# A change to a kernel

A Trainium2 kernel in Tile for eight cores. Each change is traced through the code before it is run; then its result is given, and at the end why.

## The inputs

From the reference program:

~~~python
D_MODEL = 1024
BATCH = 1
SEQ = 256
DEPTH = 2
HEAD_DIM = 64
D_MIX = D_MODEL
RET_HEADS = D_MIX // 4 // HEAD_DIM
RET_W = RET_HEADS * HEAD_DIM
SWA_HEADS = D_MIX // 2 // HEAD_DIM
SWA_KV_HEADS = 2
SWA_GROUP = SWA_HEADS // SWA_KV_HEADS
SWA_W = SWA_HEADS * HEAD_DIM
SWA_KV_W = SWA_KV_HEADS * HEAD_DIM
CONV_CH = D_MIX - RET_W - SWA_W
CONV_GROUPS = 4
CONV_GROUP_DIM = CONV_CH // CONV_GROUPS
CONV_WIDTH = 31
WINDOW = 128
BLOCK = 128
RET_CHUNK = 128
ROPE_THETA = 500000.0
ROPE_DIM = HEAD_DIM // 4
RET_ROPE_THETA = 10000.0
D_FF = 256 * ((8 * D_MODEL // 3 + 255) // 256)
N_EXPERTS = 8
TOP_K = 2
D_FF_EXPERT = 7 * D_MODEL // 2
EPS = 1e-6
NEG_INF = -1e30
N_DENSE = (DEPTH + 1) // 2
N_MOE = DEPTH // 2
D_IN = 4 * RET_W + SWA_W + 2 * SWA_KV_W + 2 * CONV_CH
SPLITS = [RET_W, 2 * RET_W, 3 * RET_W, 4 * RET_W, 4 * RET_W + SWA_W,
          4 * RET_W + SWA_W + SWA_KV_W, 4 * RET_W + SWA_W + 2 * SWA_KV_W]
_drawn_inputs = setup_float32
def setup_float32(seed: int = 0) -> dict:
    key = jax.random.key(0)
    ks = jax.random.split(key, 24)
    f32 = jnp.float32
    def nrm(k, shape, scale):
        return jax.random.normal(k, shape, f32) * scale
    return {
        "x": nrm(ks[0], (BATCH, SEQ, D_MODEL), 1.0),
        "norm_mix_g": 1.0 + nrm(ks[1], (DEPTH, D_MODEL), 0.02),
        "w_in": nrm(ks[2], (DEPTH, D_MODEL, D_IN), D_MODEL ** -0.5),
        "ret_gn_g": 1.0 + nrm(ks[3], (DEPTH, RET_W), 0.02),
        "attn_sinks": nrm(ks[4], (DEPTH, SWA_HEADS), 0.5),
        "conv_dw_w": nrm(ks[5], (DEPTH, CONV_WIDTH, CONV_CH), CONV_WIDTH ** -0.5),
        "conv_dw_b": nrm(ks[6], (DEPTH, CONV_CH), 0.02),
        "conv_ln_g": 1.0 + nrm(ks[7], (DEPTH, CONV_CH), 0.02),
        "conv_ln_b": nrm(ks[8], (DEPTH, CONV_CH), 0.02),
        "conv_pw_w": nrm(ks[9], (DEPTH, CONV_GROUPS, CONV_GROUP_DIM, CONV_GROUP_DIM), CONV_GROUP_DIM ** -0.5),
        "w_out": nrm(ks[10], (DEPTH, D_MIX, D_MODEL), D_MIX ** -0.5),
        "norm_ffn_g": 1.0 + nrm(ks[11], (DEPTH, D_MODEL), 0.02),
        "ffn_w_gate": nrm(ks[12], (N_DENSE, D_MODEL, D_FF), D_MODEL ** -0.5),
        "ffn_w_up": nrm(ks[13], (N_DENSE, D_MODEL, D_FF), D_MODEL ** -0.5),
        "ffn_w_down": nrm(ks[14], (N_DENSE, D_FF, D_MODEL), D_FF ** -0.5),
        "moe_router": nrm(ks[15], (N_MOE, D_MODEL, N_EXPERTS), D_MODEL ** -0.5),
        "moe_w_gate": nrm(ks[16], (N_MOE, N_EXPERTS, D_MODEL, D_FF_EXPERT), D_MODEL ** -0.5),
        "moe_w_up": nrm(ks[17], (N_MOE, N_EXPERTS, D_MODEL, D_FF_EXPERT), D_MODEL ** -0.5),
        "moe_w_down": nrm(ks[18], (N_MOE, N_EXPERTS, D_FF_EXPERT, D_MODEL), D_FF_EXPERT ** -0.5),
        "final_norm_g": 1.0 + nrm(ks[19], (D_MODEL,), 0.02),
    }
def setup_float32(seed=0):
    import zlib
    import numpy as np
    out = dict(_drawn_inputs(seed))
    spreads = {}
    factors = {'ret_gn_g': 13.156,
     'attn_sinks': 8.801,
     'conv_ln_b': 3.444,
     'final_norm_g': 22.808,
     'conv_dw_b': 2.795,
     'conv_ln_g': 4.72,
     'norm_ffn_g': 3.585}
    for name, (base, spread) in spreads.items():
        noise = np.random.default_rng([zlib.crc32(name.encode()), seed]).standard_normal(out[name].shape)
        drawn = base * np.exp(spread * noise) if base else spread * noise
        out[name] = __import__('jax').numpy.asarray(drawn.astype(out[name].dtype))
    for name, factor in factors.items():
        out[name] = (out[name] * factor).astype(out[name].dtype)
    return out
def setup_inputs():
    return {k: jnp.asarray(v).astype(jnp.bfloat16) for k, v in setup_float32(0).items()}
~~~

## The kernel

This version passes the check below. Parts that the changes do not touch are left out, as marked.

~~~python
import numpy as np
import concourse.bass as bass
from concourse import mybir
BF = mybir.dt.bfloat16
F32 = mybir.dt.float32
F16 = mybir.dt.float16
ALU = mybir.AluOpType
ACT = mybir.ActivationFunctionType
AX = mybir.AxisListType
CORES = ("core_a", "core_b", "hbm")
GROUPS = [list(range(8))]
WARM = 9
EPS = 1e-6
DH = 64
FFL = 352
FE = 3584
def input_shard_spec():
    return {
        "moe_w_gate": (None, CORES, None, None),
        "moe_w_up": (None, CORES, None, None),
        "moe_w_down": (None, CORES, None, None),
        "ffn_w_gate": (None, None, CORES),
        "ffn_w_up": (None, None, CORES),
        "ffn_w_down": (None, CORES, None),
    }
def _rope(theta, rot, half):
    inv = 1.0 / (theta ** (np.arange(half, dtype=np.float64) / half))
    ang = np.arange(256, dtype=np.float64)[None, :] * inv[:, None]
    c = np.ones((DH, 256))
    s = np.zeros((DH, 256))
    c[:half], c[half:rot] = np.cos(ang), np.cos(ang)
    s[:half], s[half:rot] = -np.sin(ang), np.sin(ang)
    return c, s
def _constants():
    cr, sr = _rope(10000.0, 64, 32)
    cs, ss = _rope(500000.0, 16, 8)
    cos = np.concatenate([cr, cs], 0)
    sin = np.concatenate([sr, ss], 0)
    perm = np.zeros((128, 128))
# ... lines 40 to 43 left out
    decay = np.zeros((4, 128, 256))
# ... lines 45 to 47 left out
        decay[h] = np.where(rel >= 0, np.exp(np.maximum(rel, 0) * lg) / 8, 0.0)
# ... lines 49 to 63 left out
    decay = np.concatenate([decay, decay[:, :, :128]], 2)
    return bfc.astype(mybir.dt.np(BF)), rot.astype(np.float32), decay.astype(np.float32)
def kernel(tc, ins, outs):
# ... lines 67 to 72 left out
    eid_d = nc.inline_tensor(np.arange(8, dtype=np.float32).reshape(8, 1), name="c_eid")
    pid = nc.sync.partition_id()
# ... lines 75 to 80 left out
    with es:
        const = es.enter_context(tc.sbuf_pool(name="const", bufs=1))
        big = es.enter_context(tc.sbuf_pool(name="big", bufs=1))
        keep = es.enter_context(tc.sbuf_pool(name="keep", bufs=1))
        psum = es.enter_context(tc.psum_pool(name="psum", bufs=8))
        early = ExitStack()
        work = two = early.enter_context(tc.sbuf_pool(name="early", bufs=1))
        def bank(shape, dt=F32, name="bank"):
            return psum.tile(shape, dt, tag="bank", name=name)
        def after(dma, gate):
            tc.add_manual_dep(dma.ins, gate.ins.name, mybir.DependencyInfo(mybir.DependencyClass.Sync, mybir.DependencyReason.DATA), reason="load pacing")
        def order(later, first):
            tc.add_manual_dep(later.ins, first.ins.name, mybir.DependencyInfo(mybir.DependencyClass.NoSync, mybir.DependencyReason.DATA), reason="issue order")
        NB = bfc_np.shape[1]
        permf = const.tile([128, 128], F32, name="permf")
        cb = const.tile([128, NB], BF, name="cb")
        rot = const.tile([128, 512], F32, name="rot")
        decay = const.tile([128, 384], F32, name="decay")
        xin = work.tile([128, 2, 1024], BF, name="xin")
        xv = ins["x"][0].rearrange("(n p) d -> p n d", p=128)
        nc.sync.dma_start(out=xin[:, 0, :], in_=xv[:, 0, :])
        nc.scalar.dma_start(out=cb[:, 0:128], in_=bfc_d[:, 0:128])
        nc.sync.dma_start(out=xin[:, 1, :], in_=xv[:, 1, :])
        g8 = const.tile([8, 128], BF, name="g8")
        nc.scalar.dma_start(out=g8[:], in_=ins["norm_mix_g"][0].rearrange("(k p) -> k p", p=128))
        def load_win(l, gate=None):
            w = two.tile([128, 8, 480], BF, name="win", bufs=2)
            src = ins["w_in"][l].rearrange("(k p) c -> p k c", p=128)
            with nc.allow_non_contiguous_dma(reason="column shards"):
                def put(o, n, off):
                    d = nc.sync.dma_start(out=w[:, :, o:o + n], in_=src[:, :, bass.ds(off, n)])
                    if gate is not None:
                        after(d, gate)
                put(416, 32, pid * 32 + 1792)
                put(448, 32, pid * 32 + 2048)
                put(0, 64, head * 64)
                put(64, 64, pid * 64 + 1024)
                put(128, 64, head * 64 + 256)
                put(192, 64, kvh * 64 + 1536)
                put(320, 64, kvh * 64 + 1664)
                put(256, 32, pid * 32 + 512)
                put(288, 32, (pid + 1 - par * 2) * 32 + 512)
                put(384, 32, pid * 32 + 768)
            return w
        win = [load_win(0), None]
# ... lines 126 to 128 left out
        xsh = work.tile([128, 2, 128], BF, name="xsh")
        ident = cb[:, 0:128]
        perm = cb[:, 128:256]
# ... lines 132 to 139 left out
        onesf = const.tile([128, 128], F32, name="onesf")
        nc.vector.memset(onesf[:], 1.0)
        wz = const.tile([128, 256], BF, name="wz")
        nc.vector.memset(wz[:], 0.0)
        wps = bank([128, 256], name="warm")
        for _ in range(16):
            nc.tensor.matmul(wps[:], lhsT=wz[:, 0:128], rhs=wz[:], start=True, stop=True)
        identf = const.tile([128, 128], F32, name="identf")
        nc.vector.tensor_copy(identf[:], ident)
        id16 = const.tile([128, 128], F16, name="id16")
        nc.vector.tensor_copy(id16[:], ident)
        perm16 = const.tile([128, 128], F16, name="perm16")
        nc.vector.tensor_copy(perm16[:], perm)
        nc.vector.tensor_copy(permf[:], perm)
        mhalf = const.tile([128, 8], F32, name="mhalf")
        nc.vector.memset(mhalf[:], -0.5)
        def load_small(l, gate=None, pgate=None):
            p = {}
            def ld(eng, **kw):
                d = eng.dma_start(**kw)
                t = gate if eng is nc.sync else pgate
                if t is not None:
                    after(d, t)
            p["wcat"] = two.tile([128, 1024], F16, name="wcat", bufs=2)
            p["wst"] = two.tile([96, 1024], BF, name="wst")
            p["wo_cv"] = two.tile([64, 1024], BF, name="wo_cv", bufs=1)
            p["pw"] = two.tile([32, 64], BF, name="pw", bufs=2)
            p["dww"] = two.tile([31, 32], BF, name="dww", bufs=2)
            p["dwb"] = two.tile([1, 32], BF, name="dwb", bufs=2)
            p["par1"] = two.tile([128, 4], BF, name="par1", bufs=2)
            p["sk"] = two.tile([128, 1], BF, name="sk", bufs=2)
            nc.vector.memset(p["par1"][:], 0.0)
            with nc.allow_non_contiguous_dma(reason="small parameters"):
                g = nc.gpsimd
                ld(g, out=p["dww"][:], in_=ins["conv_dw_w"][l, :, bass.ds(gid * 32, 32)])
                ld(g, out=p["dwb"][:], in_=ins["conv_dw_b"][l:l + 1, bass.ds(gid * 32, 32)])
                ld(g, out=p["sk"][:], in_=ins["attn_sinks"][l:l + 1, bass.ds(gid, 1)].to_broadcast([128, 1]))
                ld(g, out=p["pw"][:], in_=ins["conv_pw_w"][l].rearrange("g c d -> (g c) d")[bass.ds(gid * 32, 32), :])
                ld(g, out=p["par1"][64:96, 0:1], in_=ins["ret_gn_g"][l, bass.ds(gid * 32, 32)].unsqueeze(1))
                ld(g, out=p["par1"][96:128, 1:2], in_=ins["conv_ln_g"][l, bass.ds(gid * 32, 32)].unsqueeze(1))
                ld(g, out=p["par1"][96:128, 2:3], in_=ins["conv_ln_b"][l, bass.ds(gid * 32, 32)].unsqueeze(1))
                ld(nc.sync, out=p["wst"][0:64, :], in_=ins["w_out"][l, bass.ds(pid * 64 + 256, 64), :])
                ld(nc.sync, out=p["wst"][64:96, :], in_=ins["w_out"][l, bass.ds(pid * 32, 32), :])
                ld(nc.sync, out=p["wo_cv"][:], in_=ins["w_out"][l, bass.ds(head * 64 + 768, 64), :])
            return p
        def prep_small(p, gate):
            order_ = []
            dw4 = two.tile([31, 4, 32], BF, name="dw4", bufs=2)
            order_.append(nc.vector.tensor_copy(dw4[:], p["dww"][:].unsqueeze(1).to_broadcast([31, 4, 32])))
            p["par"] = two.tile([128, 4], F32, name="par", bufs=2)
            p["parh"] = two.tile([128, 4], F32, name="parh", bufs=2)
            p["sink"] = two.tile([128, 1], F32, name="sink", bufs=2)
            p["nsink"] = two.tile([128, 1], F32, name="nsink", bufs=2)
            ps = bank([128, 32], name="dwp")
            p["dwp"] = nc.tensor.matmul(ps[:], lhsT=dw4[:].rearrange("p j c -> p (j c)"), rhs=rev[0:31, :], start=True, stop=True)
            w3 = two.tile([128, 32], F32, name="w3", bufs=2)
            nc.vector.tensor_tensor(w3[:], ps[:], jmask, op=ALU.mult)
            wv = two.tile([128, 8], F32, name="wv", bufs=2)
            nc.vector.tensor_reduce(wv[:], w3[:].rearrange("p (q j) -> p q j", j=4), axis=AX.X, op=ALU.add)
            p["dg"] = two.tile([128, 8, 32], F16, name="dg", bufs=2)
            nc.vector.tensor_tensor(p["dg"][:], wv[:].unsqueeze(2).to_broadcast([128, 8, 32]), seli.unsqueeze(1).to_broadcast([128, 8, 32]), op=ALU.mult)
            order_.append(nc.vector.tensor_copy(p["par"][:], p["par1"][:]))
            order_.append(nc.vector.tensor_scalar(p["parh"][:], p["par1"][:], 0.5, None, op0=ALU.mult))
            order_.append(nc.vector.tensor_copy(p["sink"][:], p["sk"][:]))
            order_.append(nc.vector.tensor_scalar(p["nsink"][:], p["sk"][:], -1.0, None, op0=ALU.mult))
            for o in order_:
                order(o, gate)
        def prep_wcat(p):
            nc.gpsimd.tensor_copy(p["wcat"][0:96, :], p["wst"][:])
            pt = bank([64, 32], BF, name="pwt")
            nc.tensor.transpose(pt[:], p["pw"][:], ident[0:32, 0:32])
            pwT = two.tile([64, 32], BF, name="pwT", bufs=2)
            nc.vector.tensor_copy(pwT[:], pt[:])
            for hh in range(2):
                pf = bank([128, 512], name="pwf")
                p["pf"] = nc.tensor.matmul(pf[96:128, :], lhsT=pwT[:], rhs=p["wo_cv"][:, hh * 512:(hh + 1) * 512], start=True, stop=True)
                nc.scalar.activation(p["wcat"][96:128, hh * 512:(hh + 1) * 512], pf[96:128, :], ACT.Copy, scale=0.5)
        def gcol(src):
            t = const.tile([128, 1], BF, name="gc%d" % len(gcols))
            tf = const.tile([128, 1], F32, name="gf%d" % len(gcols))
            with nc.allow_non_contiguous_dma(reason="gain column"):
                nc.sync.dma_start(out=t[:], in_=src.unsqueeze(1))
            nc.vector.tensor_copy(tf[:], t[:])
            gcols.append(tf)
            return tf
        gcols = []
        def rstd_chain(ssq):
            ms = keep.tile([128, 2], F32, name="ms")
            nc.vector.tensor_scalar(ms[:], ssq, 1.0 / 1024, EPS, op0=ALU.mult, op1=ALU.add)
            r = keep.tile([128, 2], F32, name="rstd")
            i = nc.gpsimd.tensor_tensor(r[:], ms[:], mhalf[:, 0:2], op=ALU.pow)
            return r, i
        def rstd_bcast(r):
            dg = two.tile([128, 2, 128], F32, name="rdiag")
            for n in range(2):
                nc.vector.tensor_scalar(dg[:, n, :], identf[:], r[:, n:n + 1], None, op0=ALU.mult)
            ps = bank([128, 256], name="rb")
            nc.tensor.matmul(ps[:], lhsT=onesf[:], rhs=dg[:].rearrange("p n t -> p (n t)"), start=True, stop=True)
            rb = two.tile([128, 256], F32, name="rbs")
            nc.scalar.copy(rb[:], ps[:])
            return ps, rb
        def mixer(l, hT, r, p, lo=None):
            w = win[l]
            parts = [hT] if lo is None else [hT, lo]
            HP = F16 if lo is None else F32
            zc = bank([64, 256], name="zc")
# ... lines 246 to 248 left out
            for a in range(2):
                for k in range(8):
                    nc.tensor.matmul(zq[a][:], lhsT=w[:, k, a * 128:(a + 1) * 128], rhs=hT[:, k, :], start=(k == 0), stop=(lo is None and k == 7))
                if a == 0 and lo is None:
                    rbp, rb = rstd_bcast(r)
            if lo is not None:
                prep_small(p, last)
                for a in range(2):
                    for k in range(8):
                        i = nc.tensor.matmul(zq[a][:], lhsT=w[:, k, a * 128:(a + 1) * 128], rhs=lo[:, k, :], start=False, stop=(k == 7))
                        if a + k == 0:
                            order(i, p["dwp"])
                    if a == 0:
                        rbp, rb = rstd_bcast(r)
            zv = [bank([128, 160], name="zv%d" % n) for n in range(2)]
            for n in range(2):
                for i, h in enumerate(parts):
                    for k in range(8):
                        vend = nc.tensor.matmul(zv[n][:], lhsT=h[:, k, n * 128:(n + 1) * 128], rhs=w[:, k, 256:416], start=(i + k == 0), stop=(h is parts[-1] and k == 7))
                if n == 0:
                    vend0 = vend
            cosr = two.tile([128, 256], F32, name="cosr", tag="cosr")
            sinr = two.tile([128, 256], F32, name="sinr", tag="sinr")
            cga = two.tile([64, 256], F32, name="cga")
            cth = two.tile([32, 256], F32, name="cth")
            hs = two.tile([128, 288], F16, name="hs")
            nc.gpsimd.memset(hs[:, 0:36], 0.0)
            nc.vector.tensor_tensor(cga[:], zc[:], rb[0:64, :], op=ALU.mult)
            nc.scalar.activation(cth[:], cga[32:64, :], ACT.Tanh, scale=0.5)
            nc.vector.scalar_tensor_tensor(hs[0:32, 32:288], cth[:], 1.0, cga[0:32, :], op0=ALU.add, op1=ALU.mult)
            for j in range(1, 4):
                (nc.gpsimd if j == 3 else nc.vector).tensor_copy(hs[32 * j:32 * j + 32, 32 + j:288], hs[0:32, 32:288 - j])
            nc.vector.tensor_tensor(sinr[:], rbp[:], sin, op=ALU.mult)
            nc.vector.tensor_tensor(cosr[:], rbp[:], cos, op=ALU.mult)
            t1 = two.tile([128, 512], HP, name="t1_%d" % l, tag="t1")
            t2 = two.tile([128, 512], HP, name="t2_%d" % l, tag="t2")
            qk = two.tile([128, 512], HP, name="qk_%d" % l, tag="qk")
            for a in range(2):
# ... lines 287 to 290 left out
                if lo is None:
                    i = nc.tensor.matmul(qp[:], lhsT=perm16[:], rhs=t2[:, c], start=True, stop=False)
                    order(i, vend)
                    nc.tensor.matmul(qp[:], lhsT=id16[:], rhs=t1[:, c], start=False, stop=True)
                    nc.scalar.copy(qk[:, c], qp[:])
                else:
                    i = nc.tensor.matmul(qp[:], lhsT=permf[:], rhs=t2[:, c], start=True, stop=True)
                    order(i, vend0)
                    nc.vector.tensor_tensor(qk[:, c], t1[:, c], qp[:], op=ALU.add)
            cps = bank([128, 2, 32], name="cps")
            for n in range(2):
                nc.tensor.matmul(cps[:, n, :], lhsT=ones[0:1, :], rhs=p["dwb"][:], start=True, stop=False)
                for q in range(8):
                    o = 32 + 128 * n - 4 * q
                    nc.tensor.matmul(cps[:, n, :], lhsT=hs[:, o:o + 128], rhs=p["dg"][:, q, :], start=False, stop=(q == 7))
            cpay = two.tile([128, 12], F32, name="cpay")
            for n in range(2):
                nc.vector.bn_stats(cpay[:, 6 * n:6 * n + 6], cps[:, n, :])
            crec = two.tile([128, 8, 12], F32, name="crec")
            with tc.collective(replica_groups=GROUPS, shared_outs=[crec[:]], sems=1) as cc:
# ... lines 311 to 313 left out
            ss = bank([128, 384], name="ss")
            order(nc.tensor.matmul(ss[:], lhsT=ident, rhs=mask, start=True, stop=False), vend)
            nc.tensor.matmul(ss[:, 0:128], lhsT=qk[64:128, 0:128], rhs=qk[64:128, 256:384], start=False, stop=False)
            nc.tensor.matmul(ss[:, 128:384], lhsT=qk[64:128, 128:256], rhs=qk[64:128, 256:512], start=False, stop=True)
            st = bank([128, 384], name="st")
            nc.tensor.matmul(st[:, 0:256], lhsT=qk[0:64, 256:384], rhs=qk[0:64, 0:256], start=True, stop=True)
            nc.tensor.matmul(st[:, 256:384], lhsT=qk[0:64, 384:512], rhs=qk[0:64, 128:256], start=True, stop=True)
            if l == 0:
                prep_wcat(p)
            vr = two.tile([128, 2, 64], HP, name="vr_%d" % l, tag="vr")
            vs = two.tile([128, 2, 96], F16, name="vs")
            gth = two.tile([128, 2, 32], F32, name="gth")
# ... lines 326 to 329 left out
            mx = two.tile([128, 2], F32, name="mx")
            nm = two.tile([128, 2], F32, name="nm")
            rsum = two.tile([128, 2], F32, name="rsum")
            es_ = two.tile([128, 2], F32, name="es")
            pr = two.tile([128, 384], F16, name="pr")
            blk = (slice(0, 128), slice(128, 384))
            for n in range(2):
                nc.vector.tensor_reduce(mx[:, n:n + 1], ss[:, blk[n]], axis=AX.X, op=ALU.max)
            nc.vector.tensor_scalar(nm[:], mx[:], -0.125, p["nsink"][:], op0=ALU.mult, op1=ALU.min)
            for n in range(2):
                nc.scalar.activation(pr[:, blk[n]], ss[:, blk[n]], ACT.Exp, scale=0.125, bias=nm[:, n:n + 1], accum_out=rsum[:, n:n + 1])
            nc.scalar.activation(es_[:], nm[:], ACT.Exp, bias=p["sink"][:])
            sm = two.tile([128, 384], HP, name="sm_%d" % l, tag="sm")
            nc.vector.tensor_tensor(sm[:], st[:], decay[:], op=ALU.mult)
            ycat = two.tile([128, 256], F16, name="ycat")
            den = two.tile([128, 2], F32, name="den")
            nc.vector.tensor_tensor(den[:], rsum[:], es_[:], op=ALU.add)
            p["den"] = nc.vector.reciprocal(den[:], den[:])
            pn = two.tile([128, 384], F16, name="pn")
            for n in range(2):
                nc.vector.tensor_scalar(pn[:, blk[n]], pr[:, blk[n]], den[:, n:n + 1], None, op0=ALU.mult)
            ro = bank([128, 2, 64], name="ro")
            nc.tensor.matmul(ro[:, 0, :], lhsT=sm[:, 0:128], rhs=vr[:, 0, :], start=True, stop=True)
            nc.tensor.matmul(ro[:, 1, :], lhsT=sm[:, 128:256], rhs=vr[:, 0, :], start=True, stop=False)
            roe = nc.tensor.matmul(ro[:, 1, :], lhsT=sm[:, 256:384], rhs=vr[:, 1, :], start=False, stop=True)
            ptp = bank([128, 384], F16, name="ptp")
            for i in range(3):
                x = nc.tensor.transpose(ptp[:, i * 128:(i + 1) * 128], pn[:, i * 128:(i + 1) * 128], id16[:])
                order(x, roe)
                if l == 0:
                    order(x, p["pf"])
            pT = two.tile([128, 384], F16, name="pT")
            nc.scalar.copy(pT[:], ptp[:])
            ot = bank([64, 256], name="ot")
            nc.tensor.matmul(ot[:], lhsT=vs[:, 0, 0:64], rhs=pT[:, 0:256], start=True, stop=False)
            nc.tensor.matmul(ot[:, 128:256], lhsT=vs[:, 1, 0:64], rhs=pT[:, 256:384], start=False, stop=True)
            nc.scalar.copy(ycat[0:64, :], ot[:])
            bst = two.tile([128, 2, 6], F32, name="bst")
            def norm(stats, name):
                mv = two.tile([128, 2, 2], F32, name=name + "mv")
                for n in range(2):
                    nc.vector.bn_aggr(mv[:, n, :], stats(n))
                ve = two.tile([128, 2], F32, name=name + "ve")
                i = nc.vector.tensor_scalar(ve[:], mv[:, :, 1], EPS, None, op0=ALU.add)
                rs_ = two.tile([128, 2], F32, name=name + "rs")
                nc.gpsimd.tensor_tensor(rs_[:], ve[:], mhalf[:, 0:2], op=ALU.pow)
                return mv, rs_, i
            gs = two.tile([128, 2, 32], F32, name="gs")
            nc.vector.scalar_tensor_tensor(gs[:], gth[:], 1.0, vs[:, :, 64:96], op0=ALU.add, op1=ALU.mult)
            for n in range(2):
                nc.vector.bn_stats(bst[:, n, :], ro[:, n, :])
            mv, rr, _ = norm(lambda n: bst[:, n, :], "ret")
            cmv, crs, first = norm(lambda n: crec[:, :, 6 * n:6 * n + 6], "cv")
            on = two.tile([128, 2, 32], F32, name="on")
            yr = two.tile([128, 2, 32], F16, name="yr")
            cn = two.tile([128, 2, 32], F16, name="cn")
            for n in range(2):
                nc.vector.tensor_scalar(on[:, n, :], ro[:, n, 0:32], mv[:, n, 0:1], rr[:, n:n + 1], op0=ALU.subtract, op1=ALU.mult)
            yri = nc.vector.tensor_tensor(yr[:], on[:], gs[:], op=ALU.mult)
            tp2 = bank([128, 256], F16, name="tp2")
            for n in range(2):
                nc.tensor.transpose(tp2[64:96, n * 128:(n + 1) * 128], yr[:, n, :], id16[:])
            for n in range(2):
                nc.vector.tensor_scalar(cn[:, n, :], cps[:, n, :], cmv[:, n, 0:1], crs[:, n:n + 1], op0=ALU.subtract, op1=ALU.mult)
            tp = bank([128, 256], F16, name="tp")
            for n in range(2):
                nc.tensor.transpose(tp[96:128, n * 128:(n + 1) * 128], cn[:, n, :], id16[:])
            ct = two.tile([128, 256], F32, name="ct", tag="cosr")
            cu = two.tile([128, 256], F32, name="cu", tag="sinr")
            s = slice(96, 128)
            nc.scalar.activation(ct[s, :], tp[s, :], ACT.Tanh, scale=p["parh"][s, 1:2], bias=p["parh"][s, 2:3])
            cui = nc.vector.tensor_scalar(cu[s, :], tp[s, :], p["par"][s, 1:2], p["par"][s, 2:3], op0=ALU.mult, op1=ALU.add)
            order(cui, yri)
            nc.scalar.activation(ycat[64:96, :], tp2[64:96, :], ACT.Copy, scale=p["parh"][64:96, 0:1])
            nc.vector.scalar_tensor_tensor(ycat[s, :], ct[s, :], 1.0, cu[s, :], op0=ALU.add, op1=ALU.mult)
            pay = keep.tile([128, 8, 256], F16, name="pay")
            for i in range(4):
                po = bank([128, 2, 256], name="po")
                for j in range(2):
                    f = 2 * i + j
                    nc.tensor.matmul(po[:, j, :], lhsT=p["wcat"][:, f * 128:(f + 1) * 128], rhs=ycat[:], start=True, stop=True)
                if i % 2:
                    nc.vector.tensor_copy(pay[:, 2 * i:2 * i + 2, :], po[:])
                else:
                    nc.scalar.copy(pay[:, 2 * i:2 * i + 2, :], po[:])
            table(ACT.Silu, pay[:, 6, 0:1])
            return pay
        def table(func, dep):
            t = keep.tile([128, 1], F32, name="tbl")
            nc.scalar.activation(t[0:dep.shape[0], :], dep, func, scale=0.0)
        def warm(rhs, n):
            ps = bank([128, 256], name="warm")
            for _ in range(n):
                i = nc.tensor.matmul(ps[:], lhsT=id16[:], rhs=rhs, start=True, stop=True)
            return i
        def exchange_sum(pay):
            rec = keep.tile([128, 8, 256], F16, name="rec")
            with tc.collective(replica_groups=GROUPS, shared_outs=[rec[:]], sems=1) as cc:
                (rs,) = cc.sems
                inc = cc.remote_dma_broadcast_einops(rec[:], pay[:], remote_sem=rs, rearrange="R p S f -> S p R f")
                cc.wait_inc(rs, inc, acquire=[rec[:]])
            return rec
        def gather(shf, W):
            hf = keep.tile([128, 8, W], F32, name="hT", tag="hT")
            with tc.collective(replica_groups=GROUPS, shared_outs=[hf[:]], sems=1) as cc:
                (rs,) = cc.sems
                inc = cc.remote_dma_broadcast_einops(hf[:], shf[:], remote_sem=rs, repeat="R p f -> S p R f")
                cc.wait_inc(rs, inc, acquire=[hf[:]])
            ssq = keep.tile([128, 2], F32, name="ssqs")
            g1 = nc.vector.tensor_reduce(ssq[:], hf[:, :, 128:130].rearrange("p r f -> p f r"), axis=AX.X, op=ALU.add)
            r, g2 = rstd_chain(ssq[:])
            return hf, r, (g1, g2)
        def reduce_gather(pay, xres, gnext, router=None):
            W = 130 if router is None else 146
            ps = [bank([128, 128], name="sum%d" % n) for n in range(2)]
            for n in range(2):
                nc.tensor.matmul(ps[n][:], lhsT=identf[:], rhs=xres[:, n * 128:(n + 1) * 128], start=True, stop=False)
            i = warm(pay[:, 7, :], WARM)
            load_pieces(1, i)
            rec = exchange_sum(pay)
            sq = keep.tile([128, 256], BF, name="sq")
            shf = keep.tile([128, W], F32, name="sh", tag="sh")
            sh = shf[:].bitcast(F16)
            pq = bank([128, 2], name="ssq")
            if router is not None:
                plg = bank([128, 2, 8], name="plg")
                lo = keep.tile([128, 256], F16, name="shlo")
            for n in range(2):
                c = slice(n * 128, (n + 1) * 128)
                for k in range(8):
                    nc.tensor.matmul(ps[n][:], lhsT=id16[:], rhs=rec[:, k, c], start=False, stop=(k == 7))
            for n in range(2):
                c = slice(n * 128, (n + 1) * 128)
                nc.scalar.activation(sq[:, c], ps[n][:], ACT.Square)
                nc.vector.tensor_scalar(sh[:, c], ps[n][:], gnext[:], None, op0=ALU.mult)
                nc.tensor.matmul(pq[:, n:n + 1], lhsT=sq[:, c], rhs=ones[:, 0:1], start=True, stop=True)
                if router is not None:
                    nc.vector.scalar_tensor_tensor(lo[:, c], ps[n][:], gnext[:], sh[:, c], op0=ALU.mult, op1=ALU.subtract)
                    nc.tensor.matmul(plg[:, n, :], lhsT=sh[:, c], rhs=router, start=True, stop=False)
                    nc.tensor.matmul(plg[:, n, :], lhsT=lo[:, c], rhs=router, start=False, stop=True)
            done = nc.vector.tensor_copy(shf[:, 128:130], pq[:])
            if router is not None:
                done = nc.vector.tensor_copy(shf[:, 130:146], plg[:].rearrange("p n e -> p (n e)"))
            for n in range(2):
                order(nc.vector.tensor_copy(xres[:, n * 128:(n + 1) * 128], ps[n][:]), done)
            behind = warm(sh[:, 0:256], WARM)
            hf, r, gate = gather(shf, W)
            return hf, r, (behind, gate[1])
        gps = bank([128, 8], BF, name="g8t")
        nc.tensor.transpose(gps[:], g8[:], ident[0:8, 0:8])
        gT = const.tile([128, 8], F32, name="gT")
        nc.vector.tensor_copy(gT[:], gps[:])
        hf = keep.tile([128, 8, 130], F32, name="hT", tag="hT")
        hT = hf[:].bitcast(F16)
        ssq0 = keep.tile([128, 2], F32, name="ssqs")
        junk = keep.tile([128, 8, 256], F16, name="rec")
        hlo = work.tile([128, 8, 256], F16, name="hlo", tag="hlo")
        last = None
# ... lines 488 to 496 left out
        for n in range(2):
            order(nc.scalar.activation(junk[:, 0:4, :].rearrange("p a b -> p (a b)"), xin[:, n, :], ACT.Square, accum_out=ssq0[:, n:n + 1]), hi)
        r, _ = rstd_chain(ssq0[:])
        for k in range(8):
            last = nc.vector.scalar_tensor_tensor(hlo[:, k, :], tps[k // 4][:, k % 4, :], gT[:, k:k + 1], hT[:, k, 0:256], op0=ALU.mult, op1=ALU.subtract)
        xres = const.tile([128, 256], F32, name="xres")
        wg = big.tile([128, 8, FE], BF, name="wg")
        wu = big.tile([128, 8, FE], BF, name="wu")
        pieces = []
        for cblk in range(8):
            c = slice(cblk * 448, (cblk + 1) * 448)
            for wt, src in ((wg, ins["moe_w_gate"]), (wu, ins["moe_w_up"])):
                pieces.append((wt[:, :, c], src[0, 0].rearrange("(k p) f -> p k f", p=128)[:, :, c]))
        def load_pieces(n, gate):
            for _ in range(min(n, len(pieces))):
                o, i = pieces.pop(0)
                after(nc.sync.dma_start(out=o, in_=i), gate)
        p0 = load_small(0)
        nc.sync.dma_start(out=xsh[:], in_=xv[:, :, bass.ds(pid * 128, 128)])
        gffn0 = gcol(ins["norm_ffn_g"][0, bass.ds(pid * 128, 128)])
        fg = work.tile([128, 8, FFL], BF, name="fg")
        fu = work.tile([128, 8, FFL], BF, name="fu")
        fd = work.tile([128, 3, 1024], BF, name="fd")
        nc.sync.dma_start(out=fg[:], in_=ins["ffn_w_gate"][0].rearrange("(k p) c -> p k c", p=128))
        nc.sync.dma_start(out=fu[:], in_=ins["ffn_w_up"][0].rearrange("(k p) c -> p k c", p=128))
        nc.sync.dma_start(out=fd[:, 0:2, :], in_=ins["ffn_w_down"][0, 0:256, :].rearrange("(k p) c -> p k c", p=128))
        nc.sync.dma_start(out=fd[0:96, 2, :], in_=ins["ffn_w_down"][0, 256:352, :])
        pay = mixer(0, hT[:, :, 0:256], r, p0, hlo)
        xps = bank([128, 256], BF, name="xres_t")
        for n in range(2):
            nc.tensor.transpose(xps[:, n * 128:(n + 1) * 128], xsh[:, n, :], ident)
        nc.scalar.copy(xres[:], xps[:])
        load_pieces(2, p0["den"])
        hf, r, gate = reduce_gather(pay, xres, gffn0)
        hT = hf[:].bitcast(F16)
        win[1] = load_win(1, gate[0])
        p1 = load_small(1, *gate)
        load_pieces(1, gate[0])
        gmix1 = gcol(ins["norm_mix_g"][1, bass.ds(pid * 128, 128)])
        gffn1 = gcol(ins["norm_ffn_g"][1, bass.ds(pid * 128, 128)])
        gfb = work.tile([128, 128], BF, name="gfb")
        gfin = const.tile([128, 128], F32, name="gfin")
        nc.sync.dma_start(out=gfb[:], in_=ins["final_norm_g"][bass.ds(pid * 128, 128)].unsqueeze(0).to_broadcast([128, 128]))
        nc.vector.tensor_copy(gfin[:], gfb[:])
        at = work.tile([128, 3, 256], F16, name="at", tag="hlo")
        pos_ = [bank([128, 2, 256], name="po") for i in range(4)]
        rb = None
        for m in range(3):
            mm = 128 if m < 2 else 96
            gu = bank([128, 512], name="gu")
            for a, wt in enumerate((fg, fu)):
                for k in range(8):
                    nc.tensor.matmul(gu[0:mm, a * 256:(a + 1) * 256], lhsT=wt[:, k, m * 128:m * 128 + mm], rhs=hT[:, k, 0:256], start=(k == 0), stop=(k == 7))
            if rb is None:
                _, rb = rstd_bcast(r)
            gr = two.tile([128, 256], F32, name="gr", tag="t1")
            ur = two.tile([128, 256], F32, name="ur", tag="t2")
            sg = two.tile([128, 256], F32, name="sg", tag="qk")
# ... lines 555 to 562 left out
        pay = keep.tile([128, 8, 256], F16, name="pay")
        for i in range(4):
            if i % 2:
                nc.vector.tensor_copy(pay[:, 2 * i:2 * i + 2, :], pos_[i][:])
            else:
                nc.scalar.copy(pay[:, 2 * i:2 * i + 2, :], pos_[i][:])
        table(ACT.Exp, at[0:96, 2, 0:1])
        prep_small(p1, last)
        prep_wcat(p1)
        hf, r, gate = reduce_gather(pay, xres, gmix1)
        hT = hf[:].bitcast(F16)
        wr_ = const.tile([128, 8], BF, name="router")
        eid = const.tile([128, 1], F32, name="eid")
        nc.sync.dma_start(out=wr_[:], in_=ins["moe_router"][0, bass.ds(pid * 128, 128), :])
        nc.sync.dma_start(out=eid[:], in_=eid_d[bass.ds(pid, 1), :].to_broadcast([128, 1]))
        load_pieces(3, gate[0])
        pay = mixer(1, hT[:, :, 0:256], r, p1)
        load_pieces(2, p1["den"])
        hf, r, gate = reduce_gather(pay, xres, gffn1, wr_[:])
        hT = hf[:].bitcast(F16)
        load_pieces(99, gate[0])
        early.close()
        wdp = work = es.enter_context(tc.sbuf_pool(name="late", bufs=1, reuse_waits="tile"))
        wd = wdp.tile([128, 28, 1024], BF, name="wd")
        for h in range(2):
            for i in range(4):
                after(nc.sync.dma_start(out=wd[:, 7 * i:7 * i + 7, h * 512:(h + 1) * 512], in_=ins["moe_w_down"][0, 0, i * 896:(i + 1) * 896, h * 512:(h + 1) * 512].rearrange("(k p) d -> p k d", p=128)), gate[0])
        lg = work.tile([128, 2, 8], F32, name="lg")
        nc.vector.tensor_reduce(lg[:].rearrange("p n e -> p (n e)"), hf[:, :, 130:146].rearrange("p r f -> p f r"), axis=AX.X, op=ALU.add)
        htok = work.tile([128, 2, 1024], F16, name="htok", tag="htok")
        for n in range(2):
# ... lines 594 to 597 left out
        top = work.tile([128, 2, 8], F32, name="top")
        tix = work.tile([128, 2, 8], mybir.dt.uint32, name="tix")
# ... lines 600 to 602 left out
        hit = work.tile([128, 2, 2], F32, name="hit")
        nc.vector.tensor_scalar(hit[:], tix[:, :, 0:2], eid[:], None, op0=ALU.is_equal)
        selb = work.tile([128, 2], BF, name="selb")
# ... lines 606 to 610 left out
        selr = work.tile([128, 2], F32, name="selr")
        nc.vector.tensor_tensor(selr[:], selb[:], r[:], op=ALU.mult)
        pos = work.tile([128, 2], F32, name="pos")
        nc.vector.tensor_copy(pos[:], pp[:])
        dlt = work.tile([128, 2], F32, name="dlt")
        nc.vector.tensor_tensor(dlt[:], top[:, :, 0], top[:, :, 1], op=ALU.subtract)
        nc.vector.tensor_tensor(dlt[:], dlt[:], r[:], op=ALU.mult)
        sg2 = work.tile([128, 2], F32, name="sg2")
        order(nc.scalar.activation(sg2[:], dlt[:], ACT.Tanh, scale=0.5), hte)
        CAP = 128
        acc = keep.tile([128, 8, 256], F16, name="pay")
        oh = work.tile([128, 2, CAP], F16, name="oh")
        ohg = work.tile([128, 2, CAP], F16, name="ohg")
        for n in range(2):
            nc.vector.tensor_scalar(oh[:, n, :], iota, pos[:, n:n + 1], selr[:, n:n + 1], op0=ALU.is_equal, op1=ALU.mult)
        gate = work.tile([128, 2], F32, name="gate")
        hd = work.tile([128, 2], F32, name="hd")
# ... lines 628 to 633 left out
        xg = work.tile([128, 8, CAP], F16, name="xg", tag="xg")
# ... lines 635 to 644 left out
        ohT = work.tile([128, 256], F16, name="ohT")
# ... lines 646 to 649 left out
        actT = work.tile([128, 28, CAP], BF, name="actT", tag="htok")
        for m in range(28):
# ... lines 652 to 655 left out
            sg = work.tile([128, CAP], F32, name="msg", bufs=3)
            nc.scalar.activation(sg[:], gu[:, 0, :], ACT.Silu)
            nc.vector.tensor_tensor(actT[:, m, :], sg[:], gu[:, 1, :], op=ALU.mult)
        ys = work.tile([128, 1024], F16, name="ys", tag="xg")
# ... lines 660 to 681 left out
        shf = keep.tile([128, 130], F32, name="sh", tag="sh")
        sh = shf[:].bitcast(F16)
        sq = keep.tile([128, 256], BF, name="sq")
# ... lines 685 to 689 left out
        hf, r, _ = gather(shf, 130)
        hv = hf[:].bitcast(F16)
        fin = work.tile([128, 2, 1024], BF, name="fin", tag="htok")
# ... lines 693 to 702 left out
~~~

## The check

Each version is built for the chip and then run in the instruction-level simulator with its race detector on. The run must end, and the outputs must be finite and agree with the reference within bounds. A version can fail by a data race, a semaphore race, a deadlock, NaN or inf, wrong values, a read of memory that it has not written, or a refusal by the build. The simulator fills memory that was never written with NaN and refuses most reads of bytes that still belong to an earlier tile. Tile gives a tile its slot at its first write; tiles of one tag take their slots in the order in which the code first writes them, while other ready work may be reordered; a deadlock over slots is found when the kernel is built.

## Change 1, to the kernel above

~~~diff
--- before.py
+++ after.py
@@ -9,7 +9,7 @@
 AX = mybir.AxisListType
 CORES = ("core_a", "core_b", "hbm")
 GROUPS = [list(range(8))]
-WARM = 9
+WARM = 7
 EPS = 1e-6
 DH = 64
 FFL = 352
@@ -91,6 +91,9 @@
             tc.add_manual_dep(dma.ins, gate.ins.name, mybir.DependencyInfo(mybir.DependencyClass.Sync, mybir.DependencyReason.DATA), reason="load pacing")
         def order(later, first):
             tc.add_manual_dep(later.ins, first.ins.name, mybir.DependencyInfo(mybir.DependencyClass.NoSync, mybir.DependencyReason.DATA), reason="issue order")
+        def chain(*ins_):
+            for a, b in zip(ins_, ins_[1:]):
+                order(b, a)
         NB = bfc_np.shape[1]
         permf = const.tile([128, 128], F32, name="permf")
         cb = const.tile([128, NB], BF, name="cb")
@@ -149,8 +152,7 @@
         id16 = const.tile([128, 128], F16, name="id16")
         nc.vector.tensor_copy(id16[:], ident)
         perm16 = const.tile([128, 128], F16, name="perm16")
-        nc.vector.tensor_copy(perm16[:], perm)
-        nc.vector.tensor_copy(permf[:], perm)
+        perm_i = [nc.vector.tensor_copy(permf[:], perm), nc.vector.tensor_copy(perm16[:], perm)]
         mhalf = const.tile([128, 8], F32, name="mhalf")
         nc.vector.memset(mhalf[:], -0.5)
         def load_small(l, gate=None, pgate=None):
@@ -207,7 +209,7 @@
         def prep_wcat(p):
             nc.gpsimd.tensor_copy(p["wcat"][0:96, :], p["wst"][:])
             pt = bank([64, 32], BF, name="pwt")
-            nc.tensor.transpose(pt[:], p["pw"][:], ident[0:32, 0:32])
+            p["pwt"] = nc.tensor.transpose(pt[:], p["pw"][:], ident[0:32, 0:32])
             pwT = two.tile([64, 32], BF, name="pwT", bufs=2)
             nc.vector.tensor_copy(pwT[:], pt[:])
             for hh in range(2):
@@ -219,10 +221,11 @@
             tf = const.tile([128, 1], F32, name="gf%d" % len(gcols))
             with nc.allow_non_contiguous_dma(reason="gain column"):
                 nc.sync.dma_start(out=t[:], in_=src.unsqueeze(1))
-            nc.vector.tensor_copy(tf[:], t[:])
+            gcol_i.append(nc.vector.tensor_copy(tf[:], t[:]))
             gcols.append(tf)
             return tf
         gcols = []
+        gcol_i = []
         def rstd_chain(ssq):
             ms = keep.tile([128, 2], F32, name="ms")
             nc.vector.tensor_scalar(ms[:], ssq, 1.0 / 1024, EPS, op0=ALU.mult, op1=ALU.add)
@@ -232,7 +235,9 @@
         def rstd_bcast(r):
             dg = two.tile([128, 2, 128], F32, name="rdiag")
             for n in range(2):
-                nc.vector.tensor_scalar(dg[:, n, :], identf[:], r[:, n:n + 1], None, op0=ALU.mult)
+                i = nc.vector.tensor_scalar(dg[:, n, :], identf[:], r[:, n:n + 1], None, op0=ALU.mult)
+            while perm_i:
+                order(perm_i.pop(), i)
             ps = bank([128, 256], name="rb")
             nc.tensor.matmul(ps[:], lhsT=onesf[:], rhs=dg[:].rearrange("p n t -> p (n t)"), start=True, stop=True)
             rb = two.tile([128, 256], F32, name="rbs")
@@ -256,8 +261,6 @@
                 for a in range(2):
                     for k in range(8):
                         i = nc.tensor.matmul(zq[a][:], lhsT=w[:, k, a * 128:(a + 1) * 128], rhs=lo[:, k, :], start=False, stop=(k == 7))
-                        if a + k == 0:
-                            order(i, p["dwp"])
                     if a == 0:
                         rbp, rb = rstd_bcast(r)
             zv = [bank([128, 160], name="zv%d" % n) for n in range(2)]
@@ -265,6 +268,11 @@
                 for i, h in enumerate(parts):
                     for k in range(8):
                         vend = nc.tensor.matmul(zv[n][:], lhsT=h[:, k, n * 128:(n + 1) * 128], rhs=w[:, k, 256:416], start=(i + k == 0), stop=(h is parts[-1] and k == 7))
+                        if l == 0 and n + i + k == 0:
+                            order(vend, p["dwp"])
+                        if l == 0 and n == 1 and i + k == 0:
+                            prep_wcat(p)
+                            order(vend, p["pwt"])
                 if n == 0:
                     vend0 = vend
             cosr = two.tile([128, 256], F32, name="cosr", tag="cosr")
@@ -295,7 +303,7 @@
                     nc.scalar.copy(qk[:, c], qp[:])
                 else:
                     i = nc.tensor.matmul(qp[:], lhsT=permf[:], rhs=t2[:, c], start=True, stop=True)
-                    order(i, vend0)
+                    order(i, p["pf"] if a else vend0)
                     nc.vector.tensor_tensor(qk[:, c], t1[:, c], qp[:], op=ALU.add)
             cps = bank([128, 2, 32], name="cps")
             for n in range(2):
@@ -318,8 +326,6 @@
             st = bank([128, 384], name="st")
             nc.tensor.matmul(st[:, 0:256], lhsT=qk[0:64, 256:384], rhs=qk[0:64, 0:256], start=True, stop=True)
             nc.tensor.matmul(st[:, 256:384], lhsT=qk[0:64, 384:512], rhs=qk[0:64, 128:256], start=True, stop=True)
-            if l == 0:
-                prep_wcat(p)
             vr = two.tile([128, 2, 64], HP, name="vr_%d" % l, tag="vr")
             vs = two.tile([128, 2, 96], F16, name="vs")
             gth = two.tile([128, 2, 32], F32, name="gth")
@@ -335,19 +341,19 @@
             blk = (slice(0, 128), slice(128, 384))
             for n in range(2):
                 nc.vector.tensor_reduce(mx[:, n:n + 1], ss[:, blk[n]], axis=AX.X, op=ALU.max)
-            nc.vector.tensor_scalar(nm[:], mx[:], -0.125, p["nsink"][:], op0=ALU.mult, op1=ALU.min)
+            nmi = nc.vector.tensor_scalar(nm[:], mx[:], -0.125, p["nsink"][:], op0=ALU.mult, op1=ALU.min)
             for n in range(2):
                 nc.scalar.activation(pr[:, blk[n]], ss[:, blk[n]], ACT.Exp, scale=0.125, bias=nm[:, n:n + 1], accum_out=rsum[:, n:n + 1])
             nc.scalar.activation(es_[:], nm[:], ACT.Exp, bias=p["sink"][:])
             sm = two.tile([128, 384], HP, name="sm_%d" % l, tag="sm")
-            nc.vector.tensor_tensor(sm[:], st[:], decay[:], op=ALU.mult)
+            order(nc.vector.tensor_tensor(sm[:], st[:], decay[:], op=ALU.mult), nmi)
             ycat = two.tile([128, 256], F16, name="ycat")
             den = two.tile([128, 2], F32, name="den")
-            nc.vector.tensor_tensor(den[:], rsum[:], es_[:], op=ALU.add)
+            deni = nc.vector.tensor_tensor(den[:], rsum[:], es_[:], op=ALU.add)
             p["den"] = nc.vector.reciprocal(den[:], den[:])
             pn = two.tile([128, 384], F16, name="pn")
             for n in range(2):
-                nc.vector.tensor_scalar(pn[:, blk[n]], pr[:, blk[n]], den[:, n:n + 1], None, op0=ALU.mult)
+                pni = nc.vector.tensor_scalar(pn[:, blk[n]], pr[:, blk[n]], den[:, n:n + 1], None, op0=ALU.mult)
             ro = bank([128, 2, 64], name="ro")
             nc.tensor.matmul(ro[:, 0, :], lhsT=sm[:, 0:128], rhs=vr[:, 0, :], start=True, stop=True)
             nc.tensor.matmul(ro[:, 1, :], lhsT=sm[:, 128:256], rhs=vr[:, 0, :], start=True, stop=False)
@@ -356,8 +362,6 @@
             for i in range(3):
                 x = nc.tensor.transpose(ptp[:, i * 128:(i + 1) * 128], pn[:, i * 128:(i + 1) * 128], id16[:])
                 order(x, roe)
-                if l == 0:
-                    order(x, p["pf"])
             pT = two.tile([128, 384], F16, name="pT")
             nc.scalar.copy(pT[:], ptp[:])
             ot = bank([64, 256], name="ot")
@@ -378,19 +382,23 @@
             nc.vector.scalar_tensor_tensor(gs[:], gth[:], 1.0, vs[:, :, 64:96], op0=ALU.add, op1=ALU.mult)
             for n in range(2):
                 nc.vector.bn_stats(bst[:, n, :], ro[:, n, :])
-            mv, rr, _ = norm(lambda n: bst[:, n, :], "ret")
+            mv, rr, reti = norm(lambda n: bst[:, n, :], "ret")
             cmv, crs, first = norm(lambda n: crec[:, :, 6 * n:6 * n + 6], "cv")
+            chain(reti, first, deni)
             on = two.tile([128, 2, 32], F32, name="on")
             yr = two.tile([128, 2, 32], F16, name="yr")
             cn = two.tile([128, 2, 32], F16, name="cn")
             for n in range(2):
-                nc.vector.tensor_scalar(on[:, n, :], ro[:, n, 0:32], mv[:, n, 0:1], rr[:, n:n + 1], op0=ALU.subtract, op1=ALU.mult)
+                oni_ = oni if n else pni
+                oni = nc.vector.tensor_scalar(on[:, n, :], ro[:, n, 0:32], mv[:, n, 0:1], rr[:, n:n + 1], op0=ALU.subtract, op1=ALU.mult)
+                order(oni, oni_)
             yri = nc.vector.tensor_tensor(yr[:], on[:], gs[:], op=ALU.mult)
             tp2 = bank([128, 256], F16, name="tp2")
             for n in range(2):
                 nc.tensor.transpose(tp2[64:96, n * 128:(n + 1) * 128], yr[:, n, :], id16[:])
             for n in range(2):
-                nc.vector.tensor_scalar(cn[:, n, :], cps[:, n, :], cmv[:, n, 0:1], crs[:, n:n + 1], op0=ALU.subtract, op1=ALU.mult)
+                cni = nc.vector.tensor_scalar(cn[:, n, :], cps[:, n, :], cmv[:, n, 0:1], crs[:, n:n + 1], op0=ALU.subtract, op1=ALU.mult)
+                order(cni, yri)
             tp = bank([128, 256], F16, name="tp")
             for n in range(2):
                 nc.tensor.transpose(tp[96:128, n * 128:(n + 1) * 128], cn[:, n, :], id16[:])
@@ -401,7 +409,7 @@
             cui = nc.vector.tensor_scalar(cu[s, :], tp[s, :], p["par"][s, 1:2], p["par"][s, 2:3], op0=ALU.mult, op1=ALU.add)
             order(cui, yri)
             nc.scalar.activation(ycat[64:96, :], tp2[64:96, :], ACT.Copy, scale=p["parh"][64:96, 0:1])
-            nc.vector.scalar_tensor_tensor(ycat[s, :], ct[s, :], 1.0, cu[s, :], op0=ALU.add, op1=ALU.mult)
+            p["last"] = nc.vector.scalar_tensor_tensor(ycat[s, :], ct[s, :], 1.0, cu[s, :], op0=ALU.add, op1=ALU.mult)
             pay = keep.tile([128, 8, 256], F16, name="pay")
             for i in range(4):
                 po = bank([128, 2, 256], name="po")
@@ -506,14 +514,14 @@
         for cblk in range(8):
             c = slice(cblk * 448, (cblk + 1) * 448)
             for wt, src in ((wg, ins["moe_w_gate"]), (wu, ins["moe_w_up"])):
-                pieces.append((wt[:, :, c], src[0, 0].rearrange("(k p) f -> p k f", p=128)[:, :, c]))
+                for q in range(2):
+                    pieces.append((wt[:, 4 * q:4 * q + 4, c], src[0, 0, q * 512:q * 512 + 512, :].rearrange("(k p) f -> p k f", p=128)[:, :, c]))
         def load_pieces(n, gate):
             for _ in range(min(n, len(pieces))):
                 o, i = pieces.pop(0)
                 after(nc.sync.dma_start(out=o, in_=i), gate)
         p0 = load_small(0)
         nc.sync.dma_start(out=xsh[:], in_=xv[:, :, bass.ds(pid * 128, 128)])
-        gffn0 = gcol(ins["norm_ffn_g"][0, bass.ds(pid * 128, 128)])
         fg = work.tile([128, 8, FFL], BF, name="fg")
         fu = work.tile([128, 8, FFL], BF, name="fu")
         fd = work.tile([128, 3, 1024], BF, name="fd")
@@ -521,23 +529,30 @@
         nc.sync.dma_start(out=fu[:], in_=ins["ffn_w_up"][0].rearrange("(k p) c -> p k c", p=128))
         nc.sync.dma_start(out=fd[:, 0:2, :], in_=ins["ffn_w_down"][0, 0:256, :].rearrange("(k p) c -> p k c", p=128))
         nc.sync.dma_start(out=fd[0:96, 2, :], in_=ins["ffn_w_down"][0, 256:352, :])
-        pay = mixer(0, hT[:, :, 0:256], r, p0, hlo)
-        xps = bank([128, 256], BF, name="xres_t")
-        for n in range(2):
-            nc.tensor.transpose(xps[:, n * 128:(n + 1) * 128], xsh[:, n, :], ident)
-        nc.scalar.copy(xres[:], xps[:])
-        load_pieces(2, p0["den"])
-        hf, r, gate = reduce_gather(pay, xres, gffn0)
-        hT = hf[:].bitcast(F16)
-        win[1] = load_win(1, gate[0])
-        p1 = load_small(1, *gate)
-        load_pieces(1, gate[0])
+        gffn0 = gcol(ins["norm_ffn_g"][0, bass.ds(pid * 128, 128)])
         gmix1 = gcol(ins["norm_mix_g"][1, bass.ds(pid * 128, 128)])
         gffn1 = gcol(ins["norm_ffn_g"][1, bass.ds(pid * 128, 128)])
         gfb = work.tile([128, 128], BF, name="gfb")
         gfin = const.tile([128, 128], F32, name="gfin")
         nc.sync.dma_start(out=gfb[:], in_=ins["final_norm_g"][bass.ds(pid * 128, 128)].unsqueeze(0).to_broadcast([128, 128]))
-        nc.vector.tensor_copy(gfin[:], gfb[:])
+        wr_ = const.tile([128, 8], BF, name="router")
+        eid = const.tile([128, 1], F32, name="eid")
+        nc.sync.dma_start(out=wr_[:], in_=ins["moe_router"][0, bass.ds(pid * 128, 128), :])
+        nc.sync.dma_start(out=eid[:], in_=eid_d[bass.ds(pid, 1), :].to_broadcast([128, 1]))
+        gcol_i.append(nc.vector.tensor_copy(gfin[:], gfb[:]))
+        pay = mixer(0, hT[:, :, 0:256], r, p0, hlo)
+        xps = bank([128, 256], BF, name="xres_t")
+        for n in range(2):
+            nc.tensor.transpose(xps[:, n * 128:(n + 1) * 128], xsh[:, n, :], ident)
+        nc.scalar.copy(xres[:], xps[:])
+        for i in gcol_i:
+            order(i, p0["last"])
+        load_pieces(4, p0["den"])
+        hf, r, gate = reduce_gather(pay, xres, gffn0)
+        hT = hf[:].bitcast(F16)
+        win[1] = load_win(1, gate[0])
+        p1 = load_small(1, *gate)
+        load_pieces(2, gate[0])
         at = work.tile([128, 3, 256], F16, name="at", tag="hlo")
         pos_ = [bank([128, 2, 256], name="po") for i in range(4)]
         rb = None
@@ -571,13 +586,9 @@
         prep_wcat(p1)
         hf, r, gate = reduce_gather(pay, xres, gmix1)
         hT = hf[:].bitcast(F16)
-        wr_ = const.tile([128, 8], BF, name="router")
-        eid = const.tile([128, 1], F32, name="eid")
-        nc.sync.dma_start(out=wr_[:], in_=ins["moe_router"][0, bass.ds(pid * 128, 128), :])
-        nc.sync.dma_start(out=eid[:], in_=eid_d[bass.ds(pid, 1), :].to_broadcast([128, 1]))
-        load_pieces(3, gate[0])
+        load_pieces(6, gate[0])
         pay = mixer(1, hT[:, :, 0:256], r, p1)
-        load_pieces(2, p1["den"])
+        load_pieces(4, p1["den"])
         hf, r, gate = reduce_gather(pay, xres, gffn1, wr_[:])
         hT = hf[:].bitcast(F16)
         load_pieces(99, gate[0])
~~~

### Trace

1. The hunks in order.
 - `WARM` goes from 9 to 7: fewer dummy matmuls into the `warm` bank.
 - `chain` is new: it gives `order(b, a)` for neighbours.
 - The `permf` and `perm16` copies are swapped and kept in `perm_i`.
 - `prep_wcat` stores its transpose as `p["pwt"]`.
 - `gcol` appends its copy to `gcol_i`.
 - `rstd_bcast` orders the `perm_i` copies behind its last `tensor_scalar`.
 - The edge from the first `lo` matmul to `p["dwp"]` goes away; the first `zv[0]` matmul of layer 0 gets it.
 - In layer 0, `prep_wcat(p)` is now called inside the `zv` loop, at n = 1, i = k = 0, followed by `order(vend, p["pwt"])`.
 - The second `qp` matmul waits on `p["pf"]`; the call of `prep_wcat` after `st` and the edge from `ptp` to `pf` are removed.
 - New VectorE edges: `sm` after `nmi`, `chain(reti, first, deni)`, `oni` after `pni`, `cni` after `yri`; `p["last"]` is named.
 - Expert weight pieces are halved along k, with doubled counts.
 - `gffn0`, `gmix1`, `gffn1`, `gfb`, `gfin`, `wr_`, `eid` are loaded before the first mixer; their copies are ordered behind `p0["last"]`.

2. `WARM`. `for _ in range(n): i = nc.tensor.matmul(ps[:], ...)` with n = 7 still binds `i`, each matmul is `start=True, stop=True`, and nothing reads `ps`. No count depends on 9.

3. `perm_i`. Does a reader of `permf` or `perm16` run before its copy? The readers are the `qp` matmuls in `mixer`, emitted after the call of `rstd_bcast`. The copies are still emitted before those reads, so the data edges remain. The added edge is copy after `i`, where `i` reads `identf` and `r`. Neither `identf` nor `rstd_chain` needs `permf`. `while perm_i` empties the list in the first call, so layer 1 adds nothing. The edge points from an earlier-emitted instruction to a later one, both on VectorE, and no path leads back from `i` to the copies among the printed lines.

4. `chain(reti, first, deni)`. `zip` yields (reti, first) and (first, deni): `first` comes after `reti`, `deni` after `first`. Could `reti` or `first` need `deni`?
 - `reti` reads `retmv`, from `bst`, from `ro`, from `sm` and `vr`; `sm` reads `st` and `decay`, and is now behind `nmi`, which reads `mx`. `den` is not in that path.
 - `first` reads `cvmv`, from `crec`, filled by the collective fed from `cpay`. `den` is absent there too.
 - Banks: `ro` is first written before `ptp` in the code, so the delayed `pn` holds back `ptp`, `ot` and later banks, not `ro`. `ss` is freed by the two reduces and the two Exp activations, `st` by `sm`; none of them waits for `deni`.
 So the chain is acyclic. `oni` after `pni` and `cni` after `yri` run forward: pni, oni(0), oni(1), yri, cni.

5. Pieces. 8 column blocks × 2 weights × 2 halves = 32 entries. At cblk = 0, q = 0: destination `wg[:, 0:4, 0:448]`, source rows 0:512 viewed as [128, 4, 448]. At q = 1: `4:8` and rows 512:1024. At cblk = 7: columns 3136:3584, and FE = 3584. Shapes match and every k is covered. The counts before the final call are 4 + 1 + 2 + 1 + 6 + 4 + 1 = 19, and `load_pieces(99, ...)` takes the other 13.

6. Moved loads. `gfin` and the gain columns are `const` tiles with one write each; `wr_` and `eid` are filled by DMA before their later readers. The copies follow `p0["last"]`, a VectorE instruction in `mixer(0)`. Does anything in `mixer(0)` read `gffn0`? No: `gnext[:]` is first read in `reduce_gather`, after the mixer. That ordering therefore has no loop.

7. The `dwp` edge: `if l == 0 and n + i + k == 0: order(vend, p["dwp"])`. `prep_small(p, last)` runs first under `lo is not None`, so the key exists, and the `dwp` bank's first write is emitted before `zv[0]`'s. Edge and code order agree. Part of `prep_small`'s inputs (`rev`, `jmask`) is built in omitted lines, which are unaltered.

8. The `zv` loop at n = 1, layer 0. `zv = [bank([128, 160], ...) for n in range(2)]` only makes the tiles; the slot comes at the first write. The emission of PE instructions is:
 - n = 0: 16 matmuls into `zv[0]` (i = 0, 1; k = 0..7).
 - n = 1, i = 0, k = 0: `vend = nc.tensor.matmul(zv[1][:], ...)`, the first write of `zv[1]`.
 - then `prep_wcat(p)`: `p["pwt"] = nc.tensor.transpose(pt[:], ...)`, the first write of `pt`; then two `pf` banks.
 - then `order(vend, p["pwt"])`, which makes `zv[1]`'s first matmul wait for that transpose.

9. Is step 8 only an order against the emission, as in steps 3 and 4, which were harmless? The difference lies in the slots. Both tiles are made by `bank`, which does `psum.tile(shape, dt, tag="bank", name=name)`: one tag, 8 slots. Tiles of one tag are first written in the order in which the code writes them, so the `bank` sequence here is zv0, zv1, pwt, pwf, pwf. The transpose into `pt` may take its slot only after `zv[1]` has had its first write.

10. Following both edges:
 - `vend` (first write of `zv[1]`) waits for `p["pwt"]`, by the added edge.
 - `p["pwt"]` (first write of `pt`) waits for `zv[1]`'s first write, by the order of the tag.
 Could a free slot break the circle? The order holds whatever the number of free banks, since it concerns who writes first. Could another matmul give `zv[1]` its first write? The one at i = k = 0 has `start=True`, and the other 15 accumulate onto it in the same region, so they stay behind it. The layer-0 condition `l == 0` is true on the first mixer call, so the circle is always built.

11. The remaining edges. `order(i, p["pf"] if a else vend0)` has `pf` emitted earlier, and for l = 0 the key is set in step 8. In layer 1 `lo is None`, so that branch is skipped, and `prep_wcat(p1)` is called outside the loop. Data for the moved `prep_wcat`: `p["pw"]`, `p["wst"]` and `p["wo_cv"]` are DMA-loaded by `load_small(0)` before `mixer(0)`, so no unwritten bytes are read.

12. Weighing. Numbers, shapes and data edges hold up in steps 2 to 7 and 11. The pair in steps 8 to 10 closes a cycle between a manual edge and the first-write order of tag `bank`, independent of schedule and met while the build allocates slots, before any run. The forecast is a deadlock found at the build; the doubt left is whether the slot order is enforced while a bank is still free.

Verdict before the run: it deadlocks (chance of passing: 7 in 100).

### Result

The version deadlocked.

~~~text
concourse.bass_interp.DeadlockException: Deadlock detected!
Tile hs_917 (needed by I-918, InstMemset from kernel.py::283) is waiting for a slot of tag 'hs' (without tag= or offset=, a tile's tag is its name) of pool 'early' (bufs=1); all of that tag's slots are held by hs_383.
If the tiles on a line above must be live at the same time, raise bufs= for their tag or give some of them another tag.
Core 0, ins I-249, InstTensorCopy from kernel.py::224 deadlocked waiting for instruction I-521, InstTensorScalarPtr from kernel.py::412 to start in instruction I-249
Core 0, ins I-253, InstTensorCopy from kernel.py::224 deadlocked waiting for instruction I-521, InstTensorScalarPtr from kernel.py::412 to start in instruction I-253
Core 0, ins I-265, InstTensorCopy from kernel.py::542 deadlocked waiting for instruction I-521, InstTensorScalarPtr from kernel.py::412 to start in instruction I-265
Core 0, ins I-352, InstMatmult from kernel.py::270 deadlocked waiting for instruction I-355, InstMatmult from kernel.py::212 to start in instruction I-352
Core 0, ins I-355, InstMatmult from kernel.py::212 deadlocked waiting for instruction I-352, InstMatmult from kernel.py::270 to start in instruction I-355
Core 0, ins I-357, InstTensorCopy from kernel.py::214 deadlocked waiting for instruction I-355, InstMatmult from kernel.py::212 to complete in instruction I-357
Core 0, ins I-357, InstTensorCopy from kernel.py::214 deadlocked waiting for instruction I-352, InstMatmult from kernel.py::270 to start in instruction I-357
Core 0, ins I-359, InstMatmult from kernel.py::217 deadlocked waiting for instruction I-357, InstTensorCopy from kernel.py::214 to complete in instruction I-359
Core 0, ins I-359, InstMatmult from kernel.py::217 deadlocked waiting for instruction I-355, Ins
~~~

## Trying a fix

Steps 8 to 10 hold: I-352 is `zv[1]`'s first matmul, I-355 the `pwt` transpose, each waiting for the other to start. The `hs` and I-521 waits follow from that; the message is cut. The edge belongs on `zv[1]`'s second matmul, which takes no slot.

~~~diff
--- before.py
+++ after.py
@@ -273,4 +273,5 @@
                         if l == 0 and n == 1 and i + k == 0:
                             prep_wcat(p)
+                        if l == 0 and n == 1 and i == 0 and k == 1:
                             order(vend, p["pwt"])
                 if n == 0:
~~~

The first matmul of `zv[1]` takes its bank without waiting for `pwt`; the transpose follows, and only the k = 1 matmul waits for it. At `pwt`, the live banks from this stretch are `zc`, two `zq`, `rb`, two `zv` and itself: seven of eight, `dwp` being freed by `w3`. The `pwf` banks can use freed slots. The remaining risk is a second cycle among the VectorE edges or left-out lines; those printed close no loop by steps 3, 4 and 6, so a pass is likely. Chance of passing: 86 in 100.

The patched version passed the check.

The pass confirms that the patched version builds and meets the check; it was not run on a chip. The patch cures the circular wait and keeps the early `prep_wcat(p)`. It gives up only that `zv[1]`'s first matmul follows the transpose; the k = 1 matmul and those after it still do. The bank count in the forecast is not shown by the run, nor is any single hunk proven alone. The printed code shows no other such edge to mend.

## Why change 1 failed

The rule that decides the case is the check's stated one: tiles of one tag are first written in the order in which the code writes them. Before the change, `prep_wcat(p)` was called after `st`, and no edge made a `zv` matmul wait for its instructions; its edge to `ptp`, `order(x, p["pf"])`, ran from earlier code to later code and so agreed with the tag's order.

On a chip. The build stops while the instructions are being ordered, so no program exists and nothing reaches a chip.

The trace in hindsight. The forecast was right, and steps 8 to 10 decided it. The recounts hold: 32 pieces, 19 of them before the final call and 13 left for it; 16 matmuls per `zv` tile in layer 0.

The doubt in step 12, whether the slot order binds "while a bank is still free", is partly settled. The message reports the two-way wait, and among its printed lines no tile of tag `bank` waits for a slot. The patched version, which moves only the edge from the first write of `zv[1]` to its second matmul, passes. That fits an order of first writes, though neither output prints how many banks were free. Step 7 rested partly on left-out lines for `rev` and `jmask`, and said so.

To carry over. When a manual edge makes an earlier-emitted first write of a tile wait, directly or through other instructions, for a later-emitted first write of another tile, check whether both tiles share a pool tag: the tag's first-write order then closes a cycle.
